# A change to a kernel

A Trainium2 kernel in raw Bass. Each change is traced through the code before it is run; then its result is given, and at the end why.

## The inputs

From the reference program:

~~~python
D_MODEL = 2048
BATCH = 1
SEQ = 256
DEPTH = 2
N_MIXERS = 2
N_RET_LAYERS = (DEPTH + 1) // 2
N_NSA_LAYERS = DEPTH // 2
EPS = 1e-6
NEG_INF = -1e30
FORCE_SCORE = 1e4
RET_HEADS = 8
RET_DK = D_MODEL // RET_HEADS
RET_DV = 2 * RET_DK
RET_QK_W = RET_HEADS * RET_DK
RET_V_W = RET_HEADS * RET_DV
RET_IN = 2 * RET_QK_W + 2 * RET_V_W
RET_CHUNK = 128
NSA_HEADS = 16
NSA_GROUPS = 4
NSA_REP = NSA_HEADS // NSA_GROUPS
NSA_DH = D_MODEL // NSA_HEADS
NSA_WIDTH = NSA_HEADS * NSA_DH
NSA_KV = NSA_GROUPS * NSA_DH
NSA_BRANCHES = 3
NSA_IN = NSA_WIDTH + 6 * NSA_KV + NSA_HEADS * NSA_BRANCHES + NSA_WIDTH
CMP_LEN = 32
CMP_STRIDE = 16
SLC_BLOCK = 64
TOP_N = 16
WINDOW = 512
Q_BLOCK = 128
kernel_name = "interleaved_retention_nsa_gated_hybrid"
_drawn_inputs = setup_inputs
def setup_inputs(seed: int = 0) -> dict:
    key = jax.random.key(seed)
    ks = jax.random.split(key, 14)
    nrm = lambda k, shape, scale: jax.random.normal(k, shape, jnp.float32) * scale
    return {
        "x": nrm(ks[0], (BATCH, SEQ, D_MODEL), 1.0),
        "norm_g": 1.0 + nrm(ks[1], (DEPTH, D_MODEL), 0.01),
        "ret_w_in": nrm(ks[2], (N_RET_LAYERS, D_MODEL, RET_IN), D_MODEL ** -0.5),
        "ret_w_out": nrm(ks[3], (N_RET_LAYERS, RET_V_W, D_MODEL), RET_V_W ** -0.5),
        "nsa_w_in": nrm(ks[4], (N_NSA_LAYERS, D_MODEL, NSA_IN), D_MODEL ** -0.5),
        "nsa_cmp_pos_k": nrm(ks[5], (N_NSA_LAYERS, CMP_LEN, NSA_DH), 0.1),
        "nsa_cmp_w1_k": nrm(ks[6], (N_NSA_LAYERS, CMP_LEN * NSA_DH, NSA_DH), (CMP_LEN * NSA_DH) ** -0.5),
        "nsa_cmp_w2_k": nrm(ks[7], (N_NSA_LAYERS, NSA_DH, NSA_DH), NSA_DH ** -0.5),
        "nsa_cmp_pos_v": nrm(ks[8], (N_NSA_LAYERS, CMP_LEN, NSA_DH), 0.1),
        "nsa_cmp_w1_v": nrm(ks[9], (N_NSA_LAYERS, CMP_LEN * NSA_DH, NSA_DH), (CMP_LEN * NSA_DH) ** -0.5),
        "nsa_cmp_w2_v": nrm(ks[10], (N_NSA_LAYERS, NSA_DH, NSA_DH), NSA_DH ** -0.5),
        "nsa_w_out": nrm(ks[11], (N_NSA_LAYERS, NSA_WIDTH, D_MODEL), NSA_WIDTH ** -0.5),
        "final_g": 1.0 + nrm(ks[12], (D_MODEL,), 0.01),
    }
def setup_inputs(seed=0):
    import zlib
    import numpy as np
    out = dict(_drawn_inputs(seed))
    spreads = {}
    factors = {'norm_g': 4.853, 'nsa_cmp_pos_k': 8.0, 'nsa_cmp_pos_v': 3.87, 'final_g': 5.806}
    for name, (base, spread) in spreads.items():
        noise = np.random.default_rng([zlib.crc32(name.encode()), seed]).standard_normal(out[name].shape)
        drawn = base * np.exp(spread * noise) if base else spread * noise
        out[name] = __import__('jax').numpy.asarray(drawn.astype(out[name].dtype))
    for name, factor in factors.items():
        out[name] = (out[name] * factor).astype(out[name].dtype)
    return out
~~~

## The kernel

This version passes the check below. Parts that the changes do not touch are left out, as marked.

~~~python
from contextlib import ExitStack
import concourse.bass as bass
from concourse import mybir
F32 = mybir.dt.float32
F32R = mybir.dt.float32r
ACT = mybir.ActivationFunctionType
ALU = mybir.AluOpType
AX = mybir.AxisListType
P = 128
EPS = 1e-6
COLS = 512
KPC = 4
RING = 4
BRANCHES = 3
CMP_LEN, CMP_STRIDE = 32, 16
RET_HEADS = 8
# ... lines 17 to 23 stand in the diff
    TT = S // P
    KT = D // P
    H = RET_HEADS
    DK = D // H
    G = NSA_HEADS // 4
# ... lines 29 to 35 left out
    CG = D // COLS
# ... lines 37 to 40 left out
    ret_in = ret_w_in[0].rearrange("(k p) n -> p k n", p=P)
# ... lines 42 to 44 left out
    x_rows = x[0].rearrange("(t p) d -> p t d", p=P)
    out_rows = out[0].rearrange("(t p) d -> p t d", p=P)
    with ExitStack() as ctx:
        def sb(name, shape, dt=F32):
            return ctx.enter_context(nc.sbuf_tensor(name, shape, dt))
        def sem(name):
            return ctx.enter_context(nc.semaphore(name))
        w_raw = sb("w_raw", [P, RING, KPC, COLS])
        w_hi = sb("w_hi", [P, RING, KPC, COLS], F32R)
        w_lo = sb("w_lo", [P, RING, KPC, COLS], F32R)
        hT = sb("hT", [P, KT, 2, S], F32R)
        yT_hi = sb("yT_hi", [P, KPC, S], F32R)
# ... lines 57 to 62 stand in the diff
        ksT = sb("ksT", [P, G, NC + S])
        kwT = sb("kwT", [P, G, S])
        vs = sb("vs", [P, TT, KV])
        vw = sb("vw", [P, TT, KV])
        ident = sb("ident", [P, P])
# ... lines 68 to 70 left out
        cols = sb("cols", [P, 96])
        gates = sb("gates", [P, TT, NG])
        vcmp = sb("vcmp", [NC, G * DH])
        sumsq = sb("sumsq", [P, TT, CG])
# ... lines 75 to 84 left out
        hT_hi, hT_lo = hT[:, :, 0, :], hT[:, :, 1, :]
        last_head_yT = hT_hi[:, KT - KPC:KT, :], hT_lo[:, KT - KPC:KT, :]
        last_group_yT = hT_hi[:, 0:KPC, :], hT_lo[:, 0:KPC, :]
        with ExitStack() as first_layer:
            def early(name, shape, dt=F32):
                return first_layer.enter_context(nc.sbuf_tensor(name, shape, dt))
            decays = early("decays", [P, H, 2 * P])
# ... lines 92 to 128 left out
        gained = w_raw[:, :, 0:TT, :]
        pair_banks = [[ctx.enter_context(nc.psum_tensor(f"acc{a}{t}", [P, COLS], F32)) for t in range(TT)] for a in range(2)]
        side = [ctx.enter_context(nc.psum_tensor(f"side{i}", [P, COLS], F32)) for i in range(4)]
        acc = pair_banks + [side[0:2]]
# ... lines 133 to 150 stand in the diff
        v_hi_done = sem("v_hi_done")
        stats_done, mv_done, head_rstd_step, head_rstd_done = sem("stats_done"), sem("mv_done"), sem("head_rstd_step"), sem("head_rstd_done")
        side_read = sem("side_read")
        y_ready = sem("y_ready")
        yT_psum, yT_hi_done, yT_done = sem("yT_psum"), sem("yT_hi_done"), sem("yT_done")
        rstd_row_psum, rstd_row_ready = sem("rstd_row_psum"), sem("rstd_row_ready")
        window_ready, hid_psum, hid_ready, cmp_psum, cmp_ready = sem("window_ready"), sem("hid_psum"), sem("hid_ready"), sem("cmp_psum"), sem("cmp_ready")
        gw_hi, gw_done, gates_psum, gates_ready = sem("gw_hi"), sem("gw_done"), sem("gates_psum"), sem("gates_ready")
        gatesT_psum, gatesT_ready = sem("gatesT_psum"), sem("gatesT_ready")
        score_psum, score_read, negmax_ready, exp_done = sem("score_psum"), sem("score_read"), sem("negmax_ready"), sem("exp_done")
        recip_done, factor_done, prob_ready = sem("recip_done"), sem("factor_done"), sem("prob_ready")
        pT_psum, pT_ready, v_now_ready, pv_psum = sem("pT_psum"), sem("pT_ready"), sem("v_now_ready"), sem("pv_psum")
        zT_ready = sem("zT_ready")
        y32_done, nsa_hi_done, nsa_yT_done = sem("y32_done"), sem("nsa_hi_done"), sem("nsa_yT_done")
# ... lines 165 to 170 stand in the diff
        KV_Q = RET_TAIL_Q + 1
        KV_COLS = [D + i * KV for i in range(4)] + [0, D + 4 * KV, D + 5 * KV]
        KV_GROUPS = len(KV_COLS)
        def nsa_q(g):
# ... lines 175 to 178 left out
        def bank_free(pair, bank, uses):
            return acc_free[pair], 2 * uses - 1 + bank
# ... lines 181 to 205 left out
        def added(n, j):
            pair = j % 2
            return bank_free(pair, 1, (RET_TAIL_USES if n == 1 else NSA_TAIL_USES[pair]) + j // 2 + 1)
        block = ctx.enter_context(nc.Block())
        @block.sync
        def _(sp):
            def chunk(q, s, halves):
                if not known(q, 0):
                    sp.wait_ge(lo_done, 4 * q + s - 3)
                for to, src in halves:
                    sp.dma_start(to, src).then_inc(raw_in[s], 16)
            def by_rows(s, w, k0, col):
                return [(w_raw[:, s, 2 * i:2 * i + 2, :], w[:, bass.ds(k0 + 2 * i, 2), bass.ds(col, COLS)]) for i in range(2)]
            def by_columns(s, w, k0, col_a, col_b):
                return [(w_raw[:, s, :, i * DK:(i + 1) * DK], w[:, k0:k0 + KPC, bass.ds(c, DK)]) for i, c in enumerate((col_a, col_b))]
            def ret_inputs(h):
# ... lines 222 to 232 stand in the diff
            def outputs(q, w, head):
                for j in range(CG):
                    chunk(q, j, by_rows(j, w, head * KPC, j * COLS))
            ret_inputs(0)
# ... lines 237 to 257 left out
            for t in range(TT):
                for i in range(2):
                    sp.wait_ge((final_dve, final_act)[i], t + 1)
                    sp.dma_start(out_rows[:, t, :].rearrange("p (j n) -> p j n", j=CG)[:, 2 * i:2 * i + 2, :],
                                 gained[:, 2 * i:2 * i + 2, t, :]).then_inc(stored, 16)
# ... lines 263 to 273 stand in the diff
            pool.wait_ge(const_made, 1)
            def token_factor(n, tiles, step):
                pool.wait_ge(meansq_done, step + 1)
                pool.tensor_scalar(meansq[:, tiles], meansq[:, tiles], 1.0 / D, EPS, ALU.mult, ALU.add).then_inc(rstd_step, 1)
# ... lines 278 to 288 left out
            pool.wait_ge(yT_done, H)
            pool.dma_start(w1, cmp_w1_k[0].rearrange("(l d) n -> d l n", d=DH)).then_inc(w1_in, 16)
            pool.dma_start(w2[:, :], cmp_w2_k[0]).then_inc(w2_in, 16)
# ... lines 292 to 309 left out
            pool.dma_start(final_gain, final_g.rearrange("(o d) -> o d", o=1).to_broadcast([P, D])).then_inc(gain_in, 16)
# ... lines 311 to 313 left out
        def _(act):
            def high(q, s):
                act.wait_ge(raw_in[s], 32 * q + 32)
                if not known(q, 0):
                    act.wait_ge(chunk_done, 4 * q + s - 3)
# ... lines 319 to 356 stand in the diff
                    if m == 3:
                        act.wait_ge(*bank_free(0, 0, first_two))
                    act.copy(low_part[m % 3], parts[m][:, S:2 * S]).then_inc(low_copied, 1)
            def high_yT(h):
                act.wait_ge(yT_psum, h + 1)
                to = last_head_yT[0] if known(h, H - 1) else yT_hi
                for i in range(2):
                    act.copy(to[:, 2 * i:2 * i + 2, :], side[2 + i][:, :].rearrange("p (a b) -> p a b", a=2)).then_inc(yT_hi_done, 1)
            def retention(h):
                first = known(h, 0)
# ... lines 367 to 384 stand in the diff
                        act.wait_ge(chunk_done, n0 + 8)
                        if first:
                            act.wait_ge(rstd_done, 1)
                        for t in range(TT):
                            act.activation(v_hi[:, t, :], acc[0][t][:, :], ACT.Copy, scale=rstd[:, 0, t:t + 1]).then_inc(v_hi_done, 1)
                    if c == 11:
                        act.wait_ge(chunk_done, n0 + 12)
                        for t in range(TT):
                            act.activation(silu_gate[:, t, :], acc[1][t][:, :], ACT.Silu, scale=rstd[:, 0, t:t + 1]).then_inc(acc_free[1], 1)
# ... lines 394 to 403 left out
            retention(0)
            with act.Fori(1, H - 1) as h:
                retention(h)
            retention(H - 1)
# ... lines 408 to 414 stand in the diff
                act.activation(hidden[:, :], side[2][:, 0:G * NC], ACT.Silu).then_inc(hid_ready, 1)
            def head_exps(g, r):
                u = R * g + r
                act.wait_ge(negmax_ready, u + 1)
                for b in range(2):
                    for t, (a, z) in enumerate(FULL):
                        act.activation(prob[:, b, a:z], prob[:, b, a:z], ACT.Exp, bias=negmax[:, t, b + 1:b + 2],
                                       accum_out=sums[:, t, b + 1:b + 2])
                for t, a in enumerate(CMP_AT):
                    ins = act.activation(prob[:, 0, a:a + NC], prob[:, 0, a:a + NC], ACT.Exp, bias=negmax[:, t, 0:1], accum_out=sums[:, t, 0:1])
                ins.then_inc(exp_done, 1)
# ... lines 426 to 432 stand in the diff
                    act.copy(rstd_row, side[0][:, 0:S]).then_inc(rstd_row_ready, 1)
                if c % 4 == 3 and c // 4 in KV_T:
                    i = KV_T[c // 4]
                    take_low(H + i, 4 * KV_Q + c + 1, KV_USES + i + 1)
                if c in (5, 9):
                    compress(0 if c == 5 else 1)
                if c in (6, 10):
                    n = 0 if c == 6 else 1
                    act.wait_ge(cmp_psum, n + 1)
                    if n == 0:
                        act.copy(ksT[:, :, 0:NC], side[3][:, 0:G * NC].rearrange("p (g c) -> p g c", g=G)).then_inc(cmp_ready, 1)
                    else:
                        act.copy(vcmp[:, :], side[3][0:NC, :]).then_inc(cmp_ready, 1)
                if c == 16:
                    act.wait_ge(w1_in, 32)
                    act.copy(yT_hi[:, 0:3, :].rearrange("p a b -> p (a b)"), gate_w.rearrange("p a b -> p (a b)")).then_inc(gw_hi, 1)
                if c == 26:
                    act.wait_ge(gates_psum, 1)
                    for t in range(TT):
                        act.activation(gates[:, t, :], acc[0][1][:, t * NG:(t + 1) * NG], ACT.Sigmoid, scale=rstd[:, 1, t:t + 1]).then_inc(acc_free[0], 1)
# ... lines 453 to 460 left out
            def silu_z(g):
                act.wait_ge(scaled, z_at(g) - H + 1)
                act.activation(silu_zT, silu_zT, ACT.Silu).then_inc(zT_ready, 1)
            def high_y(g):
                if not known(g, 0) and not known(g, G - 1):
                    act.wait_ge(*out_projected(g))
                for t in range(TT):
                    tok = slice(t * P, (t + 1) * P)
                    act.wait_ge(y32_done, TT * g + t + 1)
                    act.copy(group_yT(g)[0][:, :, tok], y32[:, :, tok]).then_inc(nsa_hi_done, 1)
# ... lines 471 to 500 left out
            for t in range(TT):
                act.wait_ge(last_added, t + 1)
                act.wait_ge(squares_done, CG * 3 - 1 + t)
                act.activation(stage[:, t, :], res[:, t, D - COLS:D], ACT.Square, accum_out=sumsq[:, t, CG - 1:CG]).then_inc(squares_done, 1)
                act.wait_ge(rstd_done, 3 + t)
                act.wait_ge(gained_done, CG + t)
                at = gained[:, 2:4, t, :]
                act.activation(at, at, ACT.Copy, scale=rstd[:, 2, t:t + 1]).then_inc(final_act, 1)
        @block.vector
        def _(dve):
            def low(q, s):
                dve.wait_ge(hi_done, 4 * q + s + 1)
# ... lines 513 to 526 stand in the diff
                    dve.wait_ge(rstd_done, n)
                dve.tensor_reduce(meansq[:, :], sumsq[:, :, :], AX.X, ALU.add).then_inc(meansq_done, 1)
            def add_residual(chunk, pair, j):
                dve.wait_ge(chunk_done, chunk + 1)
                for t in range(TT):
                    at = res[:, t, j * COLS:(j + 1) * COLS]
                    dve.tensor_tensor(at, acc[pair][t][:, :], at, ALU.add).then_inc(acc_free[pair], 1)
            def take_v(chunk, to):
                dve.wait_ge(chunk_done, chunk)
# ... lines 536 to 538 left out
            def take_T(at, *to):
                for m in range(4):
                    dve.wait_ge(low_copied, 4 * at + m + 1)
                    dve.tensor_tensor(to[m], parts[m][:, 0:S], low_part[m % 3], ALU.add).then_inc(acc_free[m // 2], 1)
            def scale_T(to, uses, scale=1.0):
                row = bass.AP(rstd_row.tensor, rstd_row.offset, [rstd_row.ap[0], [0, 4], [1, S]])
# ... lines 545 to 562 stand in the diff
                    dve.bn_stats(bn6[:, t, :], side[t][:, :]).then_inc(stats_done, 1)
                dve.wait_ge(stats_done, TT * h + TT)
                if known(h, 0):
                    dve.wait_ge(table_loaded, 1)
# ... lines 567 to 570 left out
            def head_y(h):
                dve.wait_ge(*bank_free(1, 1, ret_uses(h) + 2))
# ... lines 573 to 577 left out
            def low_yT(h):
                hi, lo = last_head_yT if known(h, H - 1) else (yT_hi, yT_lo)
                for i in range(2):
                    dve.wait_ge(yT_hi_done, 2 * h + i + 1)
                    ins = dve.tensor_tensor(lo[:, 2 * i:2 * i + 2, :], side[2 + i][:, :].rearrange("p (a b) -> p a b", a=2),
                                            hi[:, 2 * i:2 * i + 2, :].bitcast(F32), ALU.subtract)
                ins.then_inc(yT_done, 1)
            def retention(h):
# ... lines 586 to 612 stand in the diff
                        for t in range(TT):
                            dve.wait_ge(v_hi_done, TT * h + t + 1)
                            dve.scalar_tensor_tensor(out=v_lo[:, t, :], in0=acc[0][t][:, :], scalar=rstd[:, 0, t:t + 1],
                                                     in1=v_hi[:, t, :].bitcast(F32), op0=ALU.mult, op1=ALU.subtract).then_inc(acc_free[0], 1)
# ... lines 617 to 627 left out
            with dve.Fori(1, H - 1) as h:
                retention(h)
            retention(H - 1)
            for j in range(CG):
# ... lines 632 to 642 stand in the diff
                for g in range(G):
                    base = rawT[:, g, 0:CMP_LEN]
                    raw_at = bass.AP(base.tensor, base.offset, [base.ap[0], [1, CMP_LEN], [CMP_STRIDE, NC]])
                    pos_at = bass.AP(pos.tensor, pos.offset, [pos.ap[0], [1, CMP_LEN], [0, NC]])
# ... lines 647 to 662 left out
            def head_probs(g, r):
# ... lines 664 to 667 left out
                dve.tensor_tensor(factor[:, :, :], sums[:, :, :], gates[:, :, bass.ds(g * R * BRANCHES + r * BRANCHES, BRANCHES)], ALU.mult).then_inc(factor_done, 1)
# ... lines 669 to 675 left out
            for c in range(4 * KV_GROUPS):
                n = 4 * KV_Q + c + 1
                if c == FIRST_SCORES + 1:
                    dve.wait_ge(alibi_in, 48)
# ... lines 680 to 686 stand in the diff
                    if c == 3:
                        dve.wait_ge(rstd_row_ready, 1)
                    if c == 7:
                        dve.wait_ge(window_ready, 1)
# ... lines 691 to 700 left out
                if c == 17:
                    dve.wait_ge(gw_hi, 1)
                    dve.tensor_tensor(yT_lo[:, 0:3, :].rearrange("p a b -> p (a b)"), gate_w.rearrange("p a b -> p (a b)"),
                                      yT_hi[:, 0:3, :].rearrange("p a b -> p (a b)").bitcast(F32), ALU.subtract).then_inc(gw_done, 1)
                if c == 25:
                    dve.wait_ge(gatesT_psum, 1)
                    dve.tensor_copy(gatesT, acc[0][0][0:NG, 0:S]).then_inc(gatesT_ready, 1)
                if c == 27:
                    dve.wait_ge(*bank_free(0, 1, NSA_USES[0]))
                    cmp_gates = gates[:, 0, 0:NG:BRANCHES]
                    dve.tensor_scalar(cmp_gates, cmp_gates, seen[:, 0:1], None, ALU.mult).then_inc(gates_ready, 1)
# ... lines 712 to 714 left out
            def combine(g):
                dve.wait_ge(zT_ready, g + 1)
                dve.wait_ge(pv_psum, g + 1)
                for t in range(TT):
                    dve.tensor_tensor(y32[:, :, t * P:(t + 1) * P], side[2 + t][:, :].rearrange("p (a b) -> p a b", a=R),
                                      silu_zT[:, :, t * P:(t + 1) * P], ALU.mult).then_inc(y32_done, 1)
            def low_y(g):
                hi, lo = group_yT(g)
                for t in range(TT):
                    tok = slice(t * P, (t + 1) * P)
                    dve.wait_ge(nsa_hi_done, TT * g + t + 1)
                    dve.tensor_tensor(lo[:, :, tok], y32[:, :, tok], hi[:, :, tok].bitcast(F32), ALU.subtract).then_inc(nsa_yT_done, 1)
# ... lines 727 to 759 left out
            for j in range(CG):
# ... lines 761 to 765 left out
                dve.wait_ge(*added(2, j))
                dve.wait_ge(lo_done, 4 * NSA_TAIL_Q + j + 1)
# ... lines 768 to 771 left out
            for t in range(TT):
                if t == 0:
                    dve.wait_ge(last_tile0, 1)
                    dve.wait_ge(lo_done, 4 * NSA_TAIL_Q + CG)
                else:
                    dve.wait_ge(chunk_done, 4 * NSA_TAIL_Q + CG)
                dve.tensor_tensor(res[:, t, last], acc[1][t][:, :], res[:, t, last], ALU.add).then_inc(last_added, 1)
                dve.wait_ge(last_added, t + 1)
                dve.tensor_tensor(gained[:, CG - 1, t, :], res[:, t, last], final_gain[:, last], ALU.mult).then_inc(gained_done, 1)
                dve.wait_ge(squares_done, CG * 3 + t)
                dve.wait_ge(rstd_done, 2 + t)
                dve.tensor_reduce(meansq[:, t:t + 1], sumsq[:, t:t + 1, :], AX.X, ALU.add).then_inc(meansq_done, 1)
                dve.wait_ge(rstd_done, 3 + t)
                at = gained[:, 0:2, t, :]
                dve.tensor_scalar(at, at, rstd[:, 2, t:t + 1], None, ALU.mult).then_inc(final_dve, 1)
        @block.tensor
        def _(pe):
            def chunk(q, s, xT_hi, xT_lo, k0, banks, start, stop, free=None, tile_ready=None, between=None, tile0_done=None):
                n = 4 * q + s
                pe.wait_ge(lo_done, n + 1)
# ... lines 792 to 807 left out
                ins.then_inc(chunk_done, 1)
            def in_chunk(q, c, banks, free):
                s = c % RING
                chunk(q, s, hT_hi, hT_lo, KPC * s, banks, s == 0, s == RING - 1, free if s == 0 else None)
# ... lines 812 to 846 stand in the diff
                        at = (i % 2) * S + t * P
                        ins = pe.transpose(side[2 * (j % 2) + i // 2][:, at:at + P], res[:, t, k * P:(k + 1) * P], ident[:, :])
                ins.then_inc(hT_psum, 1)
            def transpose_tiles(src, banks):
                for i in range(4):
                    for t in range(TT):
# ... lines 853 to 879 stand in the diff
                        for pair in range(2):
                            pe.wait_ge(*bank_free(pair, 1, u + 1))
                        if not first:
                            pe.wait_ge(yT_done, h)
                        else:
                            pe.wait_ge(hT_done, CG)
# ... lines 886 to 890 left out
                    if c == 8:
                        pe.wait_ge(sT_ready, h + 1)
                        pe.wait_ge(*bank_free(0, 1, u + 2))
# ... lines 894 to 902 left out
                if not first:
                    for j in range(CG):
                        if j == 0:
                            pe.wait_ge(yT_done, h)
                        out_chunk(q + 3, j, u + 2 + j // 2)
                        if j == 2 and known(h, H - 1):
                            transpose_y(h)
            def transpose_y(h):
# ... lines 911 to 916 stand in the diff
            pe.wait_ge(yT_done, H)
            for j in range(CG):
                out_chunk(RET_TAIL_Q, j, RET_TAIL_USES + j // 2, *last_head_yT)
# ... lines 920 to 926 stand in the diff
                    pe.wait_ge(score_read, u)
                if r == 0:
                    if known(g, 0):
                        pe.wait_ge(cmp_ready, 2)
                        pe.wait_ge(scaled, len(KV_T))
                    else:
                        pe.wait_ge(scaled, z_at(g) - H)
# ... lines 934 to 939 left out
            for c in range(4 * KV_GROUPS):
                i = c // 4
                if c < 4:
                    pe.wait_ge(hT_done, CG + c + 1)
                if i in KV_T:
                    chunk_T(KV_Q + i, c, (KV_USES + KV_T[i], KV_USES + KV_T[i]))
# ... lines 946 to 952 stand in the diff
                    for t in range(TT):
                        ins = pe.matmul(side[0][:, t * P:(t + 1) * P], rstd[:, 1, t:t + 1].to_broadcast([P, P]), ident[:, :], start=True, stop=True)
                    ins.then_inc(rstd_row_psum, 1)
                if c in (5, 9):
# ... lines 957 to 962 left out
                if c in (6, 10):
# ... lines 964 to 966 left out
                    if n == 0:
                        pe.matmul(side[3][:, 0:G * NC], w2[:, :], hidden[:, :], start=True, stop=True).then_inc(cmp_psum, 1)
# ... lines 969 to 973 left out
                if c == 24:
                    pe.wait_ge(gw_done, 1)
                    pe.wait_ge(*bank_free(0, 1, NSA_USES[0] - 1))
# ... lines 977 to 1003 left out
            def weighted_values(g):
# ... lines 1005 to 1007 left out
                for t, tiles in enumerate((((0, 0),), ((1, 0), (2, 1)))):
                    first = True
                    for b in range(2):
                        for tile, keys in tiles:
                            pe.matmul(side[2 + t][:, :], v_now[:, 2 * b + keys, :], pT[:, b, tile, :], start=first, stop=False)
                            first = False
                    ins = pe.matmul(side[2 + t][:, :], vc_now[:, :], pTc[0:NC, t, :], start=False, stop=True)
                ins.then_inc(pv_psum, 1)
            def sparse(g):
                q = nsa_q(g)
                u0, u1 = nsa_uses(g)
                for c, kind in enumerate(nsa_chunks(g)):
# ... lines 1020 to 1024 left out
                    else:
                        j = c % 4
                        uses = (u0, u1)[j % 2] + (1 if g == G - 1 else 2) + j // 2
# ... lines 1028 to 1031 left out
                        transpose_probs(g, PROBS_AFTER[g].index(c))
                    if c in SCORES_AFTER[g]:
                        head_scores(*SCORES_AFTER[g][c])
            for g in range(G):
                sparse(g)
# ... lines 1037 to 1044 stand in the diff
    log_g = np.log1p(-np.exp2(-5.0 - np.arange(RET_HEADS)))
    diff = np.arange(2 * P)[None, :] - p[:, None]
    dk = 2048 // RET_HEADS
    dec = np.where(diff >= 0, np.exp(np.maximum(diff, 0)[None] * log_g[:, None, None]), 0.0) * dk ** -0.5
    slopes = -np.exp2(-8.0 * np.arange(1, NSA_HEADS + 1) / NSA_HEADS)
# ... lines 1050 to 1065 left out
def kernel(**inputs):
    import numpy as _np
    import concourse.bacc as _bacc
    from concourse import mybir as _mybir
# ... lines 1070 to 1076 stand in the diff
        arrays[f"in_{name}"] = a
        args.append(nc.dram_tensor(f"in_{name}", a.shape, _mybir.dt.from_np(a.dtype), kind="ExternalInput").ap())
    args.append(nc.dram_tensor("out_0", given["x"].shape, _mybir.dt.float32, kind="ExternalOutput").ap())
    trunk(nc, *args)
    r = _run(nc, [arrays], core_ids=[0])
    return r.results[0]["out_0"]
~~~

## The check

Each version is built for the chip and then run in the instruction-level simulator with its race detector on. The run must end, and the outputs must be finite and agree with the reference within bounds. A version can fail by a data race, a semaphore race, a deadlock, NaN or inf, wrong values, a read of memory that it has not written, or a refusal by the build. The simulator fills memory that was never written with NaN and refuses most reads of bytes that still belong to an earlier tile.

## Change 1, to the kernel above

~~~diff
--- before.py
+++ after.py
@@ -17,7 +17,7 @@
 NSA_HEADS = 16
 def known(n, value):
     return type(n) is int and n == value
-def trunk(nc, x, norm_g, ret_w_in, ret_w_out, nsa_w_in, cmp_pos_k, cmp_w1_k, cmp_w2_k, cmp_pos_v,
+def trunk(nc, x, x_cols, columns, ret_w_in, ret_w_out, nsa_w_in, cmp_w1_k, cmp_w2_k,
           cmp_w1_v, cmp_w2_v, nsa_w_out, final_g, identity, decay, neg_slopes, distance,
           cmp_seen, out):
     _, S, D = x.shape
@@ -57,6 +57,7 @@
         yT_lo = sb("yT_lo", [P, KPC, S], F32R)
         res = sb("res", [P, TT, D])
         stage = sb("stage", [P, TT, COLS])
+        xT = res[:, :, :].rearrange("p t d -> p (t d)").rearrange("p (k s) -> p k s", k=KT)
         stage_row = stage[:, :, :].rearrange("p t n -> p (t n)")
         rstd_row = stage_row[:, 3 * S:4 * S]
         low_part = [stage_row[:, i * S:(i + 1) * S] for i in range(3)]
@@ -133,18 +134,20 @@
         parts = [pair_banks[m // 2][m % 2] for m in range(4)]
         raw_in = [sem(f"raw_in{s}") for s in range(RING)]
         hi_done, lo_done = sem("hi_done"), sem("lo_done")
-        first_hi, first_lo = sem("first_hi"), sem("first_lo")
+        x_piece = [sem(f"x_piece{i}") for i in range(5)]
+        w_piece = [sem(f"w_piece{i}") for i in range(5)]
+        hi_piece, lo_piece, hT_hi_piece, hT_piece = sem("hi_piece"), sem("lo_piece"), sem("hT_hi_piece"), sem("hT_piece")
         chunk_done = sem("chunk_done")
         acc_free = [sem("acc_free0"), sem("acc_free1")]
         x_in = [sem(f"x_in{j}") for j in range(CG)]
-        ident_in, norm_g_in, pos_in, decays_in = sem("ident_in"), sem("norm_g_in"), sem("pos_in"), sem("decays_in")
+        rows_in = [sem(f"rows_in{t}") for t in range(TT)]
+        ident_in, cols_in, first_decay_in, decays_in = sem("ident_in"), sem("cols_in"), sem("first_decay_in"), sem("decays_in")
         alibi_in = sem("alibi_in")
         w1_in, w2_in, gain_in = sem("w1_in"), sem("w2_in"), sem("gain_in")
         stored = sem("stored")
-        cols_psum, cols_ready = sem("cols_psum"), sem("cols_ready")
         hT_psum, hT_hi_done, hT_done = sem("hT_psum"), sem("hT_hi_done"), sem("hT_done")
         squares_done, meansq_done, rstd_step, rstd_done = sem("squares_done"), sem("meansq_done"), sem("rstd_step"), sem("rstd_done")
-        const_made, table_loaded = sem("const_made"), sem("table_loaded")
+        const_made, table_loaded, warm_made = sem("const_made"), sem("table_loaded"), sem("warm_made")
         part_done, low_copied, scaled = sem("part_done"), sem("low_copied"), sem("scaled")
         v_taken = sem("v_taken")
         sT_psum, sT_masked, sT_hi_done, sT_ready, o_psum = sem("sT_psum"), sem("sT_masked"), sem("sT_hi_done"), sem("sT_ready"), sem("o_psum")
@@ -165,6 +168,10 @@
         last_tile0, last_added = sem("last_tile0"), sem("last_added")
         gained_done, final_dve, final_act = sem("gained_done"), sem("final_dve"), sem("final_act")
         RET_C = 16
+        PIECES = (((0, 1), (1, 2), (2, 3), (3, 4)), ((0, 2), (2, 4)), ((0, 2), (2, 4)), ((0, 4),))
+        WHOLE = (0, 3, 4, 5)
+        def piece_done(j, p, part, whole, count):
+            return (part, WHOLE[j] + p + 1) if p < len(PIECES[j]) - 1 else (whole, count)
         def ret_q(h):
             return 4 * h - 1 if not known(h, 0) else 0
         RET_TAIL_Q = 4 * H - 1
@@ -222,11 +229,22 @@
                 q = ret_q(h)
                 for c in range(12):
                     s = c % RING
-                    if c < 4:
-                        if known(h, 0):
-                            sp.dma_start(res[:, :, s * COLS:(s + 1) * COLS], x_rows[:, :, s * COLS:(s + 1) * COLS]).then_inc(x_in[s], 16)
+                    if c < 4 and known(h, 0):
+                        for p, (a, z) in enumerate(PIECES[c]):
+                            ks = slice(KPC * c + a, KPC * c + z)
+                            x_done = x_in[c] if z == KPC else x_piece[WHOLE[c] + p]
+                            w_done = raw_in[c] if z == KPC else w_piece[WHOLE[c] + p]
+                            if c:
+                                sp.dma_start(xT[:, ks, :], x_cols[:, ks, :]).then_inc(x_done, 16)
+                            for i in range(2):
+                                sp.dma_start(w_raw[:, c, a:z, i * DK:(i + 1) * DK], ret_in[:, ks, i * D:i * D + DK]).then_inc(w_done, 16)
+                    elif c < 4:
                         chunk(q, s, by_columns(s, ret_in, KPC * s, h * DK, D + h * DK))
                     elif c < 8:
+                        if known(h, 0) and c in (6, 7):
+                            if c == 6:
+                                sp.wait_ge(hT_done, CG)
+                            sp.dma_start(res[:, c - 6, :], x_rows[:, c - 6, :]).then_inc(rows_in[c - 6], 16)
                         chunk(q + 1, s, by_rows(s, ret_in, KPC * s, 2 * D + h * COLS))
                     else:
                         chunk(q + 2, s, by_rows(s, ret_in, KPC * s, 4 * D + h * COLS))
@@ -263,11 +281,12 @@
             sp.wait_ge(stored, 16 * 2 * TT)
         @block.gpsimd
         def _(pool):
-            pool.dma_start(stage[0:CMP_LEN, 1, 0:P], cmp_pos_k[0]).then_inc(pos_in, 16)
-            pool.dma_start(stage[CMP_LEN:2 * CMP_LEN, 1, 0:P], cmp_pos_v[0]).then_inc(pos_in, 16)
             pool.memset(minus_half[:, :], -0.5).then_inc(const_made, 1)
             pool.wait_ge(x_in[CG - 1], 16)
-            pool.dma_start(decays[:, :, :], decay).then_inc(decays_in, 16)
+            pool.dma_start(decays[:, 0:1, :], decay[:, 0:1, :]).then_inc(first_decay_in, 16)
+            pool.dma_start(ident[:, :], identity).then_inc(ident_in, 16)
+            pool.wait_ge(rows_in[TT - 1], 16)
+            pool.dma_start(decays[:, 1:H, :], decay[:, 1:H, :]).then_inc(decays_in, 16)
             pool.dma_start(slopes[:, :], neg_slopes).then_inc(alibi_in, 16)
             pool.dma_start(dist[:, :], distance).then_inc(alibi_in, 16)
             pool.dma_start(seen[:, :], cmp_seen).then_inc(alibi_in, 16)
@@ -319,38 +338,42 @@
                 act.copy(w_hi[:, s, :, :], w_raw[:, s, :, :]).then_inc(hi_done, 1)
             def ahead(q, c):
                 high(q + (c + 3) // RING, (c + 3) % RING)
-            def norm_high(layer, j):
-                act.wait_ge(hT_psum, CG * layer + j + 1)
-                if layer == 0 and j == 0:
-                    act.wait_ge(cols_ready, 1)
+            def norm_high(j):
+                act.wait_ge(hT_psum, j + 1)
                 for i in range(KPC):
                     k = KPC * j + i
-                    ins = act.activation(hT_hi[:, k, :], side[2 * (j % 2) + i // 2][:, (i % 2) * S:(i % 2 + 1) * S], ACT.Copy,
-                                         scale=cols[:, KT * layer + k:KT * layer + k + 1])
+                    ins = act.activation(hT[:, k, 0, :], side[2 * (j % 2) + i // 2][:, (i % 2) * S:(i % 2 + 1) * S], ACT.Copy,
+                                         scale=cols[:, KT + k:KT + k + 1])
                 ins.then_inc(hT_hi_done, 1)
+            def first_high(j):
+                for p, (a, z) in enumerate(PIECES[j]):
+                    act.wait_ge(x_in[j] if z == KPC else x_piece[WHOLE[j] + p], 16)
+                    for k in range(KPC * j + a, KPC * j + z):
+                        ins = act.activation(hT[:, k, 0, :], xT[:, k, :], ACT.Copy, scale=cols[:, k:k + 1])
+                    ins.then_inc(hT_hi_done if z == KPC else hT_hi_piece, 1)
+                    act.wait_ge(raw_in[j] if z == KPC else w_piece[WHOLE[j] + p], 32)
+                    act.copy(w_hi[:, j, a:z, :], w_raw[:, j, a:z, :]).then_inc(hi_done if z == KPC else hi_piece, 1)
+            def first_squares(t):
+                act.wait_ge(rows_in[t], 16)
+                for i in range(2):
+                    act.wait_ge(*(bank_free(1, 1, 1) if t + i == 0 else (squares_done, 2 * t + i)))
+                    for j in range(2 * i, 2 * i + 2):
+                        ins = act.activation(stage[:, j % 2, :], res[:, t, j * COLS:(j + 1) * COLS], ACT.Square, accum_out=sumsq[:, t, j:j + 1])
+                    ins.then_inc(squares_done, 1)
             def squares(n, j):
-                if n == 0:
-                    act.wait_ge(x_in[j], 16)
-                    act.wait_ge(cols_psum, 2)
-                else:
-                    act.wait_ge(*added(n, j))
-                if n or j:
-                    act.wait_ge(squares_done, CG * n + j)
+                act.wait_ge(*added(n, j))
+                act.wait_ge(squares_done, CG * n + j)
                 for t in range(TT):
                     ins = act.activation(stage[:, t, :], res[:, t, j * COLS:(j + 1) * COLS], ACT.Square, accum_out=sumsq[:, t, j:j + 1])
                 ins.then_inc(squares_done, 1)
-            act.dma_start(ident[:, :], identity).then_inc(ident_in, 16)
-            act.dma_start(stage[0:2 * KT, 0, 0:P], norm_g.rearrange("l (k p) -> (l k) p", p=P)).then_inc(norm_g_in, 16)
+            act.dma_start(cols[:, :], columns).then_inc(cols_in, 16)
+            for i in range(KPC):
+                act.dma_start(xT[:, i, :], x_cols[:, i, :]).then_inc(x_in[0] if i == KPC - 1 else x_piece[i], 16)
             act.wait_ge(const_made, 1)
             act.activation(eps[:, :], minus_half[:, :], ACT.Square).then_inc(table_loaded, 1)
-            norm_high(0, 0)
-            act.wait_ge(raw_in[0], 32)
-            for i in range(2):
-                act.copy(w_hi[:, 0, 2 * i:2 * i + 2, :], w_raw[:, 0, 2 * i:2 * i + 2, :]).then_inc((first_hi, hi_done)[i], 1)
-            norm_high(0, 1)
-            high(0, 1)
-            squares(0, 0)
-            squares(0, 1)
+            act.wait_ge(cols_in, 16)
+            for j in range(CG):
+                first_high(j)
             def take_low(at, chunk, first_two, which=range(4)):
                 for m in which:
                     act.wait_ge(*((part_done, 3 * at + m + 1) if m < 3 else (chunk_done, chunk)))
@@ -367,18 +390,13 @@
                 q = ret_q(h)
                 n0 = 4 * q
                 for c in range(12 if first else RET_C):
-                    if first and c < 3:
-                        high((c + 2) // RING, (c + 2) % RING)
-                    if not first or c > 1:
+                    if not first or c > 0:
                         ahead(q, c)
-                    if first and c < 2:
-                        norm_high(0, 2 + c)
-                        squares(0, 2 + c)
+                    if first and c in (5, 6):
+                        first_squares(c - 5)
                     if c == 3:
-                        if first:
-                            act.wait_ge(squares_done, CG)
                         take_low(h, n0 + 4, ret_uses(h) + 1)
-                    if c == 6:
+                    if c == (7 if first else 6):
                         act.wait_ge(sT_masked, h + 1)
                         act.copy(sT_hi[:, :], sT[:, :]).then_inc(sT_hi_done, 1)
                     if c == 7:
@@ -408,7 +426,7 @@
             for j in range(CG):
                 ahead(RET_TAIL_Q, j)
                 if j:
-                    norm_high(1, j - 1)
+                    norm_high(j - 1)
                 squares(1, j)
             def compress(n):
                 act.wait_ge(hid_psum, n + 1)
@@ -426,7 +444,7 @@
             for c in range(4 * KV_GROUPS):
                 ahead(KV_Q, c)
                 if c == 0:
-                    norm_high(1, 3)
+                    norm_high(3)
                 if c == 3:
                     act.wait_ge(rstd_row_psum, 1)
                     act.wait_ge(squares_done, 2 * CG)
@@ -513,14 +531,24 @@
                 dve.tensor_tensor(w_lo[:, s, :, :], w_raw[:, s, :, :], w_hi[:, s, :, :].bitcast(F32), ALU.subtract).then_inc(lo_done, 1)
             def ahead(q, c):
                 low(q + (c + 3) // RING, (c + 3) % RING)
-            def norm_low(layer, j):
-                dve.wait_ge(hT_hi_done, CG * layer + j + 1)
+            def norm_low(j):
+                dve.wait_ge(hT_hi_done, CG + j + 1)
                 for i in range(KPC):
                     k = KPC * j + i
-                    ins = dve.scalar_tensor_tensor(out=hT_lo[:, k, :], in0=side[2 * (j % 2) + i // 2][:, (i % 2) * S:(i % 2 + 1) * S],
-                                                   scalar=cols[:, KT * layer + k:KT * layer + k + 1], in1=hT_hi[:, k, :].bitcast(F32),
+                    ins = dve.scalar_tensor_tensor(out=hT[:, k, 1, :], in0=side[2 * (j % 2) + i // 2][:, (i % 2) * S:(i % 2 + 1) * S],
+                                                   scalar=cols[:, KT + k:KT + k + 1], in1=hT[:, k, 0, :].bitcast(F32),
                                                    op0=ALU.mult, op1=ALU.subtract)
                 ins.then_inc(hT_done, 1)
+            def first_low(j):
+                for p, (a, z) in enumerate(PIECES[j]):
+                    dve.wait_ge(*piece_done(j, p, hT_hi_piece, hT_hi_done, j + 1))
+                    for k in range(KPC * j + a, KPC * j + z):
+                        ins = dve.scalar_tensor_tensor(out=hT[:, k, 1, :], in0=xT[:, k, :], scalar=cols[:, k:k + 1], in1=hT[:, k, 0, :].bitcast(F32),
+                                                       op0=ALU.mult, op1=ALU.subtract)
+                    ins.then_inc(hT_done if z == KPC else hT_piece, 1)
+                    dve.wait_ge(*piece_done(j, p, hi_piece, hi_done, j + 1))
+                    dve.tensor_tensor(w_lo[:, j, a:z, :], w_raw[:, j, a:z, :], w_hi[:, j, a:z, :].bitcast(F32),
+                                      ALU.subtract).then_inc(lo_done if z == KPC else lo_piece, 1)
             def mean_square(n):
                 dve.wait_ge(squares_done, CG * n + CG)
                 if n:
@@ -545,18 +573,9 @@
                 for pair in range(2):
                     dve.wait_ge(*bank_free(pair, 1, uses[pair]))
                 dve.scalar_tensor_tensor(out=to, in0=to, scalar=scale, in1=row, op0=ALU.mult, op1=ALU.mult).then_inc(scaled, 1)
-            dve.wait_ge(cols_psum, 1)
-            dve.tensor_copy(cols[:, 0:2 * KT], acc[1][0][:, 0:2 * KT]).then_inc(cols_ready, 1)
-            dve.wait_ge(cols_ready, 1)
-            norm_low(0, 0)
-            for i in range(2):
-                dve.wait_ge((first_hi, hi_done)[i], 1)
-                half = slice(2 * i, 2 * i + 2)
-                dve.tensor_tensor(w_lo[:, 0, half, :], w_raw[:, 0, half, :], w_hi[:, 0, half, :].bitcast(F32), ALU.subtract).then_inc((first_lo, lo_done)[i], 1)
-            dve.wait_ge(cols_psum, 2)
-            dve.tensor_copy(cols[:, 2 * KT:96], acc[1][1][:, 0:2 * CMP_LEN]).then_inc(cols_ready, 1)
-            norm_low(0, 1)
-            low(0, 1)
+            dve.memset(stage[:, 0, 0:P], 0.0).then_inc(warm_made, 1)
+            for j in range(CG):
+                first_low(j)
             def head_stats(h):
                 dve.wait_ge(o_psum, h + 1)
                 for t in range(TT):
@@ -586,27 +605,23 @@
                 first = known(h, 0)
                 q = ret_q(h)
                 for c in range(12 if first else RET_C):
-                    if first and c < 3:
-                        low((c + 2) // RING, (c + 2) % RING)
-                    if not first or c > 1:
+                    if not first or c > 0:
                         ahead(q, c)
-                    if first and c < 2:
-                        norm_low(0, 2 + c)
-                    if first and c == 1:
+                    if first and c == 6:
                         mean_square(0)
                     if c == 3:
                         take_T(h, qT[:, 0, :], qT[:, 1, :], kT[:, 0, :], kT[:, 1, :])
-                    if c == 5:
+                    if c == (7 if first else 5):
                         dve.wait_ge(sT_psum, h + 1)
+                        dve.wait_ge(first_decay_in if first else decays_in, 16)
                         if first:
-                            dve.wait_ge(decays_in, 16)
                             dve.wait_ge(rstd_done, 1)
                         mask = decays[:, bass.ds(h, 1), :].rearrange("p a b -> p (a b)")
                         for t, (a, z) in enumerate(((0, 2 * P), (2 * P, 3 * P))):
                             ins = dve.scalar_tensor_tensor(out=sT[:, a:z], in0=side[2][:, a:z], scalar=rstd[:, 0, t:t + 1], in1=mask[:, 0:z - a],
                                                            op0=ALU.mult, op1=ALU.mult)
                         ins.then_inc(sT_masked, 1)
-                    if c == 6:
+                    if c == (7 if first else 6):
                         dve.wait_ge(sT_hi_done, h + 1)
                         dve.tensor_tensor(sT_lo[:, :], sT[:, :], sT_hi[:, :].bitcast(F32), ALU.subtract).then_inc(sT_ready, 1)
                     if c == 7:
@@ -632,11 +647,11 @@
                 ahead(RET_TAIL_Q, j)
                 add_residual(4 * RET_TAIL_Q + j, j % 2, j)
                 if j:
-                    norm_low(1, j - 1)
+                    norm_low(j - 1)
             def make_window(n):
                 dve.wait_ge(scaled, n + 1)
                 if n == 0:
-                    dve.wait_ge(cols_ready, 2)
+                    dve.wait_ge(cols_in, 16)
                 if n:
                     dve.wait_ge(hid_psum, n)
                 pos = cols[:, 2 * KT + CMP_LEN * n:2 * KT + CMP_LEN * (n + 1)]
@@ -680,7 +695,7 @@
                     head_scores(0, 0)
                 ahead(KV_Q, c)
                 if c == 0:
-                    norm_low(1, 3)
+                    norm_low(3)
                 if c == 1:
                     mean_square(1)
                 if c in (3, 7, 11, 19, 23):
@@ -812,35 +827,40 @@
             def chunk_T(q, c, uses, between=None):
                 s = c % RING
                 n = 4 * q + s
-                by_halves = known(n, 0)
-                pe.wait_ge(*((first_lo, 1) if by_halves else (lo_done, n + 1)))
+                pe.wait_ge(lo_done, n + 1)
                 for m in range(4):
                     if m == 2 and between:
                         between()
-                    if s == 0 and not known(uses[0], 0):
+                    if s == 0:
                         pe.wait_ge(*bank_free(m // 2, m % 2, uses[m // 2]))
-                    if by_halves and m >= 2:
-                        pe.wait_ge(cols_ready, m - 1)
                     w = slice(m * P, (m + 1) * P)
                     for i in range(KPC):
                         k = KPC * s + i
-                        if by_halves and m == 0 and i == KPC // 2:
-                            pe.wait_ge(lo_done, 1)
                         pe.matmul(parts[m][:, :], w_hi[:, s, i, w], hT[:, k, :, :], start=(k == 0), stop=False)
                         ins = pe.matmul(parts[m][:, 0:S], w_lo[:, s, i, w], hT[:, k, 0, :], start=False, stop=(k == KT - 1))
                     if s == RING - 1 and m < 3:
                         ins.then_inc(part_done, 1)
                 ins.then_inc(chunk_done, 1)
+            def first_chunk_T(j):
+                for p, (a, z) in enumerate(PIECES[j]):
+                    pe.wait_ge(*piece_done(j, p, hT_piece, hT_done, j + 1))
+                    pe.wait_ge(*piece_done(j, p, hi_piece, hi_done, j + 1))
+                    for i in range(a, z):
+                        k = KPC * j + i
+                        for m in range(4):
+                            pe.matmul(parts[m][:, :], w_hi[:, j, i, m * P:(m + 1) * P], hT[:, k, :, :], start=(k == 0), stop=False)
+                    pe.wait_ge(*piece_done(j, p, lo_piece, lo_done, j + 1))
+                    for i in range(a, z):
+                        for m in range(4):
+                            ins = pe.matmul(parts[m][:, 0:S], w_lo[:, j, i, m * P:(m + 1) * P], hT[:, KPC * j + i, 0, :], start=False, stop=False)
+                ins.then_inc(chunk_done, 1)
             def out_chunk(q, j, uses, hi=yT_hi, lo=yT_lo, tile_ready=None, between=None, tile0_done=None):
                 pair = j % 2
                 chunk(q, j, hi, lo, 0, acc[pair], True, True, lambda t: bank_free(pair, t, uses), tile_ready, between, tile0_done)
-            def transpose_norm(layer, j):
-                if layer == 0:
-                    pe.wait_ge(x_in[j], 16)
-                else:
-                    pe.wait_ge(*added(1, j))
+            def transpose_norm(j):
+                pe.wait_ge(*added(1, j))
                 if j >= 2:
-                    pe.wait_ge(hT_done, CG * layer + j - 1)
+                    pe.wait_ge(hT_done, CG + j - 1)
                 for i in range(KPC):
                     k = KPC * j + i
                     for t in range(TT):
@@ -853,27 +873,23 @@
                         at = (i % 2) * S + t * P
                         ins = pe.transpose(side[banks[i // 2]][:, at:at + P], src[:, t, i * P:(i + 1) * P], ident[:, :])
                 return ins
-            pe.wait_ge(ident_in, 16)
-            transpose_norm(0, 0)
-            pe.wait_ge(norm_g_in, 16)
-            pe.transpose(acc[1][0][:, 0:2 * KT], stage[0:2 * KT, 0, 0:P], ident[0:2 * KT, 0:2 * KT]).then_inc(cols_psum, 1)
-            transpose_norm(0, 1)
-            pe.wait_ge(pos_in, 32)
-            pe.transpose(acc[1][1][:, 0:2 * CMP_LEN], stage[0:2 * CMP_LEN, 1, 0:P], ident[0:2 * CMP_LEN, 0:2 * CMP_LEN]).then_inc(cols_psum, 1)
+            pe.wait_ge(warm_made, 1)
+            for i in range(10):
+                pe.matmul(side[3][:, 0:P], stage[:, 0, 0:P], stage[:, 0, 0:P], start=True, stop=True)
             def retention(h):
                 first = known(h, 0)
                 q = ret_q(h)
                 u = ret_uses(h)
                 for c in range(12):
-                    if first and c < 4:
-                        pe.wait_ge(hT_done, c + 1)
-                    if c < 4:
+                    if first and c < 3:
+                        first_chunk_T(c)
+                    elif c < 4:
+                        if first:
+                            pe.wait_ge(hT_done, CG)
                         chunk_T(q, c, (u, u))
                     else:
                         pair = c // 4 - 1
                         in_chunk(q + c // 4, c, acc[pair], lambda t: bank_free(pair, t, u + 1))
-                    if first and c < 2:
-                        transpose_norm(0, 2 + c)
                     if c == 0 and not first:
                         transpose_y(h - 1)
                     if c == 4:
@@ -911,6 +927,7 @@
                 pe.wait_ge(y_ready, h + 1)
                 transpose_tiles(y_sb, (2, 3)).then_inc(yT_psum, 1)
             retention(0)
+            pe.wait_ge(ident_in, 16)
             with pe.Fori(1, H - 1) as h:
                 retention(h)
             retention(H - 1)
@@ -920,7 +937,7 @@
                 if j == 1:
                     pe.wait_ge(side_read, H)
                 if j:
-                    transpose_norm(1, j - 1)
+                    transpose_norm(j - 1)
             def head_scores(g, r):
                 u = R * g + r
                 if not known(u, 0):
@@ -946,7 +963,7 @@
                 else:
                     in_chunk(KV_Q + i, c, acc[2], (lambda t: (v_taken, 1)) if i == 6 else (lambda t: (rstd_row_ready, 1)))
                 if c == 0:
-                    transpose_norm(1, 3)
+                    transpose_norm(3)
                 if c == 2:
                     pe.wait_ge(rstd_done, 2)
                     pe.wait_ge(hT_done, 2 * CG - 1)
@@ -1037,8 +1054,14 @@
             for j in range(CG):
                 out_chunk(NSA_TAIL_Q, j, NSA_TAIL_USES[j % 2] + j // 2, *group_yT(G - 1), (nsa_yT_done, TT * G - 1) if j == 0 else None,
                           tile0_done=last_tile0 if j == CG - 1 else None)
-_INS = ["x", "norm_g", "ret_w_in", "ret_w_out", "nsa_w_in", "nsa_cmp_pos_k", "nsa_cmp_w1_k", "nsa_cmp_w2_k",
-        "nsa_cmp_pos_v", "nsa_cmp_w1_v", "nsa_cmp_w2_v", "nsa_w_out", "final_g"]
+_INS = ["ret_w_in", "ret_w_out", "nsa_w_in", "nsa_cmp_w1_k", "nsa_cmp_w2_k",
+        "nsa_cmp_w1_v", "nsa_cmp_w2_v", "nsa_w_out", "final_g"]
+def by_partition(x, norm_g, pos_k, pos_v):
+    import numpy as np
+    S, D = x.shape[1:]
+    xT = x[0].T.reshape(D // P, P, S).transpose(1, 0, 2)
+    g = norm_g.reshape(norm_g.shape[0] * D // P, P).T
+    return {"x": x, "x_cols": np.ascontiguousarray(xT), "columns": np.ascontiguousarray(np.concatenate([g, pos_k[0].T, pos_v[0].T], 1))}
 def shape_constants(S, NC):
     import numpy as np
     p = np.arange(P)
@@ -1070,7 +1093,9 @@
     from concourse.bass_utils import run_bass_kernel_spmd as _run
     nc = _bacc.Bacc("TRN2", target_bir_lowering=False, num_devices=1)
     arrays, args = {}, []
-    given = {name: _np.ascontiguousarray(inputs[name]) for name in _INS}
+    laid = [_np.ascontiguousarray(inputs[name]) for name in ("x", "norm_g", "nsa_cmp_pos_k", "nsa_cmp_pos_v")]
+    given = by_partition(*laid)
+    given.update({name: _np.ascontiguousarray(inputs[name]) for name in _INS})
     S = given["x"].shape[1]
     given.update(shape_constants(S, (S - CMP_LEN) // CMP_STRIDE + 1))
     for name, a in given.items():
~~~

### Trace

1. The diff in order.
   - `trunk` takes `x_cols, columns`. `xT` is a view over `res`.
   - New semaphores are `x_piece`, `w_piece` (5 each), four piece counters, `rows_in`, `cols_in`, `first_decay_in` and `warm_made`. `cols_psum`, `cols_ready`, `first_hi`, `first_lo`, `norm_g_in` and `pos_in` go.
   - `PIECES`, `WHOLE` and `piece_done` are added.
   - SP loads transposed x and the first weights by piece, then x by rows at c 6 and 7.
   - Pool splits `decays` and loads `ident` later.
   - ACT gets `first_high` and `first_squares`. The head-0 `sT_hi` copy moves from c 6 to 7.
   - DVE gets a memset of `stage` and `first_low`. Head-0 mask and `sT_lo` move to c 7, `mean_square(0)` to c 6.
   - PE gets 10 warm matmuls into `side[3]`, `first_chunk_T`, and `ident_in` after head 0. Layer-0 transposes go.
   - The host gets `by_partition`.

2. Host layout. `x[0].T` is [2048,256]. Reshape and transpose give [128,16,256] with element (p,k,s) = x[s, 128k+p], matching `ret_in` "(k p) n -> p k n". `columns` has 32 gain columns plus 32 + 32 position columns = 96, the width of `cols`. Layer 0 uses columns k, layer 1 `KT + k`, positions start at `2 * KT`. Dictionary order x, x_cols, columns, then `_INS` matches the new signature.

3. Does the view fit? `res` holds 2×2048 = 4096 elements per partition, and 16×256 = 4096. Row tile 0 later covers xT k 0..7, tile 1 covers k 8..15. Both are overwritten, which step 6 tests.

4. Piece indices. `PIECES[0]` gives non-final p = 0,1,2, hence semaphores 0,1,2. j=1 gives 3, j=2 gives 4, j=3 has none, so five suffice. `piece_done` asks for counts 1,2,3, then 4, then 5, and final pieces use `j + 1`. ACT and DVE increment in exactly that order. Each `w_piece` gets two DMAs, 32, and ACT waits for 32. `raw_in[c]` also reaches 32 on the final piece, so `32 * q + 32` at q=1 still means 64. ACT itself loads x for j=0: `x_piece[0..2]`, then `x_in[0]` at i=3. Every wait asks for the full DMA count, as the Trainium skill's DMA page demands.

5. Does each reader of `cols` have an ordering? ACT waits `cols_in` 16 before `first_high`. DVE's `first_low` waits on ACT's `hT_hi_piece` or `hT_hi_done`, which follow. `make_window` waits `cols_in` directly. Closed.

6. Row loads over `xT`. SP waits `hT_done, CG` = 4 before both. The fourth increment comes on DVE's last read of `xT`, and DVE had waited for ACT's `hT_hi_done` 4, hence for ACT's reads and all x DMAs. SP reaches c=6 after chunks needing only `lo_done` 1 and 2. No reader is left when the rows land. `add_residual` reads `res` much later, behind ACT's waits on `rows_in[0]` and `rows_in[1]`.

7. PE `first_chunk_T`. At j=0, p=0, the piece is k=0: four matmuls with `start=True`, each covering 512 columns of its own bank, then four low matmuls over columns 0..255 with `start=False`. Only k=0 starts, so no bits are cleared again. j=1 and 2 accumulate, and c=3 goes through `chunk_T` with k 12..15, where the last has `stop=True`. `part_done` still comes from s=3. Before each read PE waits for hT, hi and lo pieces. `chunk_done` gets one increment per j, so counts 1,2,3 hold, and chunk 3 makes 4. The removed `known(uses[0], 0)` exception concerned only s=0 of head 0, which no longer runs there.

8. `ahead` alignment. `first_high` covers (0,0..3). With c > 0, c=1 gives (1,0), c=2 (1,1), c=3 (1,2), c=5 (2,0). c=0 would repeat (0,3) and is skipped. DVE matches. Slot reuse at (1,0): SP waits `lo_done` 1, ACT waits `chunk_done` 1, and PE's reads of every slot-0 piece precede it.

9. The warm-up. DVE writes `stage[:, 0, 0:P]`, PE waits `warm_made`. The first overwriter of `stage` is ACT's `take_low` at c=3, which waits `part_done` 1, later on PE than the ten matmuls. `side[3]` has no reader before PE writes it again. The operands are fp32 in SBUF, output 128 columns of a bank: legal.

10. `first_squares` against `low_part`. `stage` holds parts that DVE reads in `take_T`. The wait is `bank_free(1, 1, 1)` = `acc_free[1]` ≥ 2. DVE's m=2 and m=3 give exactly 1 and 2, the latter after all four reads. `squares_done` then runs 1,2,3,4, with waits 1,2,3 guarding each reuse of the stage halves. The old `wait_ge(squares_done, CG)` before `take_low` is gone. At head 0 the low copies now precede the squares and are ordered through DVE. At head 1, DVE's `mean_square(0)` waited for 4 before `sT_ready`, PE waited for that at c=8, and `part_done` follows it.

11. Could head 0 lock up? ACT at c=5 needs `high(2,0)`: `raw_in[0]` 96 and `chunk_done` 5. SP's c=8 load needs `lo_done` 5, from DVE c=1. PE chunk 4 needs `acc_free[0]` from `take_T` at DVE c=3, which needs ACT c=3. All are earlier. DVE at c=6 does its `low(2,1)` and waits for squares 4. ACT gives them at c=6, after `rows_in`, which SP issues independently. Pool waits `rows_in[1]`, then computes the factor.

12. c=7. DVE does `low(2,2)`, whose `high` needs `chunk_done` 7; PE reaches that before its `sT_ready` wait at c=8. DVE masks and gives `sT_masked`, ACT copies and gives `sT_hi_done`, DVE gives `sT_ready`. Only then does ACT compute `v_hi`, needing chunk 8 in count, PE's c=7. The printed order on both engines agrees, so no cycle forms. Lines 886 to 890 are left out; the scores they should hold come after the `hT_done` and bank waits.

13. Layer 1 counters. `hT_psum` has no layer-0 increments, and `norm_high(j)` asks j+1. `hT_hi_done` and `hT_done` keep four from layer 0, and their users ask `CG + ...`. `squares_done` starts at 4 as `CG * n + j` expects.

14. `decays` and `ident`. Head 0 reads only row 0 behind `first_decay_in`; other heads wait `decays_in`. The DMAs write disjoint bytes. The printed head-0 PE code never uses `ident`; `transpose_y(0)` runs inside the loop, after `ident_in`.

15. No SBUF tensor is added, and the semaphores, counted from the printed declarations, stay below the 256 on the core, of which some are reserved. The riskiest new access is the row DMA over `xT`, closed by `sp.wait_ge(hT_done, CG)`; next is the square scratch over `low_part`, closed by `bank_free(1, 1, 1)`. No fault was found, so a clean run with unchanged results is the forecast.

Verdict before the run: it passes the check (chance of passing: 86 in 100).

### Result

The version passed the check. It also gave the right result on a Trainium2 chip.

## Why change 1 passed

A near version failed with a semaphore race:

~~~text
SemaphoreRace: DVE (I-1815) waits for semaphore $131 decays_in >= 16, which can be met by Pool (I-681) (incremented it to 16) and also by Pool (I-684) (incremented it to 32): on hardware the wait may pass after either.
~~~

From that version to this one:

~~~diff
--- before.py
+++ after.py
@@ -142,5 +142,5 @@
         x_in = [sem(f"x_in{j}") for j in range(CG)]
         rows_in = [sem(f"rows_in{t}") for t in range(TT)]
-        ident_in, cols_in, decays_in = sem("ident_in"), sem("cols_in"), sem("decays_in")
+        ident_in, cols_in, first_decay_in, decays_in = sem("ident_in"), sem("cols_in"), sem("first_decay_in"), sem("decays_in")
         alibi_in = sem("alibi_in")
         w1_in, w2_in, gain_in = sem("w1_in"), sem("w2_in"), sem("gain_in")
@@ -284,5 +284,5 @@
             pool.memset(minus_half[:, :], -0.5).then_inc(const_made, 1)
             pool.wait_ge(x_in[CG - 1], 16)
-            pool.dma_start(decays[:, 0:1, :], decay[:, 0:1, :]).then_inc(decays_in, 16)
+            pool.dma_start(decays[:, 0:1, :], decay[:, 0:1, :]).then_inc(first_decay_in, 16)
             pool.dma_start(ident[:, :], identity).then_inc(ident_in, 16)
             pool.wait_ge(rows_in[TT - 1], 16)
@@ -614,5 +614,5 @@
                     if c == (7 if first else 5):
                         dve.wait_ge(sT_psum, h + 1)
-                        dve.wait_ge(decays_in, 16 if first else 32)
+                        dve.wait_ge(first_decay_in if first else decays_in, 16)
                         if first:
                             dve.wait_ge(rstd_done, 1)
~~~

The likeliest break was the mask table, now loaded by two Pool DMAs. Row 0 goes out after `pool.wait_ge(x_in[CG - 1], 16)`. Rows 1 to 7 go out after `pool.wait_ge(rows_in[TT - 1], 16)`, and nothing holds that second DMA until head 0 has passed its wait on DVE. In the near version both incremented `decays_in` and head 0 waited for 16. The message says exactly this: the wait can be met by Pool (I-681), which brought it to 16, or by Pool (I-684), which brought it to 32.

Here `first_decay_in` has one DMA and `decays_in` has one. `dve.wait_ge(first_decay_in if first else decays_in, 16)` therefore asks for the full count of one DMA. The deciding rule comes from the message, and the Trainium skill's DMA page has the chip side: two DMAs in flight on one semaphore can fill each other's count. Whether the near version would read stale decays on a chip is not run.

The other reused bytes also hold. `sp.wait_ge(hT_done, CG)` keeps the row loads off `xT`, and `bank_free(1, 1, 1)`, which is `acc_free[1]` at 2, keeps the squares off `low_part`.

The trace in hindsight. The forecast was right. Step 14 came closest to the near fault: it paired head 0 with `first_decay_in` and the rest with `decays_in`. It argued disjoint bytes and never asked what one shared counter would do. Steps 6 and 10 closed the memory reuse, with correct counts.

Step 12 is false in "Only then does ACT compute `v_hi`", placed after `sT_ready`. ACT has no wait on `sT_ready`; `v_hi` follows its own `sT_hi` copy and waits `chunk_done` at `n0 + 8` and `rstd_done`. The absence of a cycle is unaffected.

The head-0 score code that step 12 leaned on stands in left-out lines; the pass settles that this run did not lock up.

To carry over. When one DMA is split into two and an early reader needs only the first part, check that the early wait's semaphore cannot also be incremented by the second DMA while that wait is pending, unless that increment is ordered after the first DMA's.
